# A change to a kernel

A Trainium2 kernel in raw Bass. Each change is traced through the code before it is run; then its result is given, and at the end why.

## The inputs

From the reference program:

~~~python
D_MODEL = 1024
BATCH = 1
SEQ = 512
DEPTH = 1
DEC_BATCH = 8
DEC_SEQ = 1
PAST_LEN = 4096
PAGE_SIZE = 128
CHUNK_A = 128
A_WIDTH = D_MODEL
A_HEADS = 8
A_HEAD_DIM = A_WIDTH // A_HEADS
B_HEADS = 4
B_KEY_DIM = D_MODEL // 2
B_VAL_DIM = D_MODEL
B_HK = B_KEY_DIM // B_HEADS
B_HV = B_VAL_DIM // B_HEADS
GATE_RANK = 16
GATE_NORMALIZER = 16.0
CHUNK_B = 64
N_MEM = 256
C_HEADS = 4
C_WIDTH = D_MODEL
C_HD = C_WIDTH // C_HEADS
N_BRANCH = 3
EPS = 1e-6
IN_SIZES = (A_WIDTH, A_WIDTH, A_WIDTH, B_KEY_DIM, B_KEY_DIM, B_VAL_DIM, GATE_RANK,
            B_VAL_DIM, C_WIDTH, C_WIDTH, N_BRANCH * D_MODEL)
IN_COLS = sum(IN_SIZES)
kernel_name = "gated_parallel_gmlp_gla_memxattn_step"
_drawn_inputs = setup_inputs
def setup_inputs(seed: int = 0) -> dict:
    key = jax.random.key(seed)
    ks = jax.random.split(key, 24)
    f32 = jnp.float32
    nrm = lambda k, shape, sc: jax.random.normal(k, shape, f32) * sc
    return {
        "x_prompt": nrm(ks[0], (BATCH, SEQ, D_MODEL), 1.0),
        "x_sample": nrm(ks[1], (DEC_BATCH, DEC_SEQ, D_MODEL), 1.0),
        "state_gla": nrm(ks[2], (DEPTH, DEC_BATCH, B_HEADS, B_HK, B_HV), 0.5),
        "cache_mem_k": nrm(ks[3], (DEPTH, DEC_BATCH, N_MEM, C_HEADS, C_HD), 1.0),
        "cache_mem_v": nrm(ks[4], (DEPTH, DEC_BATCH, N_MEM, C_HEADS, C_HD), 1.0),
        "mem_prompt": nrm(ks[5], (BATCH, N_MEM, D_MODEL), 1.0),
        "g_norm": 1.0 + nrm(ks[6], (DEPTH, D_MODEL), 0.05),
        "w_in": nrm(ks[7], (DEPTH, D_MODEL, IN_COLS), D_MODEL ** -0.5),
        "b_gate": nrm(ks[8], (DEPTH, N_BRANCH * D_MODEL), 0.1),
        "w_s": nrm(ks[9], (DEPTH, A_HEADS, CHUNK_A, CHUNK_A), CHUNK_A ** -0.5),
        "b_s": 1.0 + nrm(ks[10], (DEPTH, A_HEADS, CHUNK_A), 0.1),
        "ln_v_g": 1.0 + nrm(ks[11], (DEPTH, A_WIDTH), 0.05),
        "ln_v_b": nrm(ks[12], (DEPTH, A_WIDTH), 0.05),
        "w_g_up": nrm(ks[13], (DEPTH, GATE_RANK, B_KEY_DIM), GATE_RANK ** -0.5),
        "b_g": nrm(ks[14], (DEPTH, B_KEY_DIM), 0.1),
        "gn_g": 1.0 + nrm(ks[15], (DEPTH, B_HV), 0.05),
        "g_mem": 1.0 + nrm(ks[16], (DEPTH, D_MODEL), 0.05),
        "w_mem_kv": nrm(ks[17], (DEPTH, D_MODEL, 2 * C_WIDTH), D_MODEL ** -0.5),
        "w_branch": nrm(ks[18], (DEPTH, N_BRANCH, A_WIDTH, D_MODEL), A_WIDTH ** -0.5),
        "w_out": nrm(ks[19], (DEPTH, D_MODEL, D_MODEL), D_MODEL ** -0.5),
        "g_final": 1.0 + nrm(ks[20], (D_MODEL,), 0.05),
    }
def setup_inputs(seed=0):
    import zlib
    import numpy as np
    out = dict(_drawn_inputs(seed))
    spreads = {}
    factors = {'b_gate': 3.911, 'b_s': 2.957, 'gn_g': 4.042, 'cache_mem_k': 3.839, 'cache_mem_v': 3.033}
    for name, (base, spread) in spreads.items():
        noise = np.random.default_rng([zlib.crc32(name.encode()), seed]).standard_normal(out[name].shape)
        drawn = base * np.exp(spread * noise) if base else spread * noise
        out[name] = __import__('jax').numpy.asarray(drawn.astype(out[name].dtype))
    for name, factor in factors.items():
        out[name] = (out[name] * factor).astype(out[name].dtype)
    return out
~~~

## The kernel

This version passes the check below. Parts that the changes do not touch are left out, as marked.

~~~python
from contextlib import ExitStack
import concourse.bass as bass
from concourse import mybir
ALU = mybir.AluOpType
ACT = mybir.ActivationFunctionType
F32 = mybir.dt.float32
F32R = mybir.dt.float32r
AX_X = mybir.AxisListType.X
P = 128
D = 1024
KT = D // P
T = 512
NT = T // P
B = 8
TT = T + B
HALF = TT // 2
MEM = 256
MT = MEM // P
BH, BK, BV = 4, 128, 256
# ... lines 20 to 22 left out
RANK = 16
SUB = 64
# ... lines 25 to 27 left out
TRI = 1.0 / 16.0
O_AU, O_AV, O_AZ = 0, D, 2 * D
O_QK = 3 * D
O_BV = O_QK + D
O_GD = O_BV + D
# ... lines 33 to 62 left out
def bass_gated_parallel_step(nc, x_prompt, x_sample, state_gla, cache_mem_k, cache_mem_v,
# ... lines 64 to 71 left out
    win = w_in[0]
# ... lines 73 to 80 left out
    with ExitStack() as ctx:
        def sb(name, shape, dt=F32):
            return ctx.enter_context(nc.sbuf_tensor(name, shape, dt))
        def overlay(*layouts):
            out = []
            for n, layout in enumerate(layouts):
                own = ExitStack()
                out.append([own.enter_context(nc.sbuf_tensor(*t)) for t in layout])
                if n < len(layouts) - 1:
                    own.close()
                else:
                    ctx.enter_context(own)
            return out
        sems = {}
        def sem(name):
            if name not in sems:
                sems[name] = ctx.enter_context(nc.semaphore(name))
            return sems[name]
        h_hi = sb("h_hi", [P, KT, TT], F32R)
        h_lo = sb("h_lo", [P, KT, TT], F32R)
        x_hi = sb("x_hi", [P, KT, TT], F32R)
        x_lo = sb("x_lo", [P, KT, TT], F32R)
        gate = sb("gate", [P, KT, TT])
# ... lines 104 to 107 left out
        w_lo = sb("w_lo", [P, 4, KT, P], F32R)
        stage = sb("stage", [P, 2, TT])
        (att, (tok,)) = overlay(
            [("k_hi", [P, 2, MEM], F32R), ("k_lo", [P, 2, MEM], F32R),
             ("v_hi", [P, MT, CD], F32R), ("v_lo", [P, MT, CD], F32R),
# ... lines 113 to 127 stand in the diff
        ksT = sb("ksT", [P, BH, B])
# ... lines 129 to 135 stand in the diff
        mv = small[:, 56:58]
        lstd = small[:, 58:59]
        lrst = small[:, 59:60]
        kss_last = small[:, 60:64]
        dstat = small[:, 64:70]
        eps_col = small[:, 70:71]
        def piece(base, at, shape):
            n = 1
            for s in shape:
                n *= s
            v = base[:, at:at + n]
            if len(shape) == 2:
                v = v.rearrange("p (a b) -> p a b", b=shape[1])
# ... lines 149 to 168 stand in the diff
        v_bc = [stage[:, :, :].rearrange("p s t -> p (s t)")[:, 0:D], work[:, 1792:1792 + D]]
        lng = piece(work, 0, (D,))
        lnb = piece(work, D, (D,))
        bs_bc = piece(work, 2 * D, (AH, P))
        mtmp = piece(work, 3 * D, (TT,))
        wsT = state[:, :, :].rearrange("p h v -> p (h v)").rearrange("p (h t) -> p h t", t=P)
        gate_flat = gate[:, :, :].rearrange("p k t -> p (k t)")
# ... lines 176 to 183 stand in the diff
        x_in = piece(t1_flat, 0, (NT, D))
        kc = piece(gate_flat, 0, (4, D))
        q_bc = piece(work, 0, (3, D))
        p32 = gate_flat[0:B * CH, 2 * D:2 * D + MEM]
        pz = piece(work, 3592, (MT, B, 2 * CH))
# ... lines 189 to 201 left out
        mm = ctx.enter_context(nc.psum_tensor("mm", [P, 2, 2, 512], F32))
        p45 = ctx.enter_context(nc.psum_tensor("p45", [P, 2, 512], F32))
        p67 = ctx.enter_context(nc.psum_tensor("p67", [P, 2, 512], F32))
        o_bank = [mm[:, n // 2, n % 2, :] for n in range(4)]
        p45_8 = p45[:, :, :].rearrange("p a (b c) -> p (a b) c", c=P)
# ... lines 207 to 214 stand in the diff
        hi_ready = sem("hi_ready")
        split_done = sem("split_done")
# ... lines 217 to 219 left out
        tr_used = sem("tr_used")
        stage_used = sem("stage_used")
        spilled = {n: [sem(f"{n}_spilled0"), sem(f"{n}_spilled1")] for n in ("K", "CQ")}
# ... lines 223 to 227 left out
        def _(sp):
# ... lines 229 to 238 left out
            for name in NAMES:
                def body(it, g):
                    for s in range(2):
                        wait(sp, split_done, g + 2 * s - 2)
                        src = source[name][:, bass.ds(it * 512 + 256 * s, 256)]
# ... lines 244 to 267 left out
        def _(pool):
            steps = [0]
            def link(*instructions):
                for ins in instructions:
                    ins.then_inc(sem("pool_link"), 1)
                steps[0] += len(instructions)
                pool.wait_ge(sem("pool_link"), steps[0])
            link(pool.memset(ident[:, :], 0.0), pool.memset(tri[:, :, :], TRI))
            pool.affine_select(out=ident[:, :], in_=ident[:, :], compare_op=ALU.not_equal, fill=1.0, base=0,
                               pattern=[[-1, P]], channel_multiplier=1).then_inc(sem("ident_ready"), 1)
            link(*[pool.affine_select(out=tri[:, a, :], in_=tri[:, a, :], compare_op=ALU.is_ge, fill=0.0, base=0,
                                      pattern=[[1, P]], channel_multiplier=-1) for a in range(2)])
# ... lines 280 to 290 stand in the diff
            pool.wait_ge(tr_used, KT)
            pool.dma_start(k_prompt[0, 0].rearrange("(n p) h d -> p n (h d)", p=P), tok[:, 0:2, :]).then_inc(sem("kv_stored"), 16)
# ... lines 293 to 296 left out
            for j in range(KT):
                pool.wait_ge(evac_done, first("CQ") + j + 1)
                pool.dma_start(scr_qT[:, j, :], stage[:, j % 2, 0:T]).then_inc(spilled["CQ"][j % 2], 16)
            def load_state(b):
                pool.dma_start(s_in[:, b % 4], state_gla[0, b].rearrange("h k v -> k h v")).then_inc(sem(f"ring_loaded{b % 4}"), 16)
            def load_sample_v(b):
                pool.dma_start(v_bc[b % 2], scr_v[b:b + 1, :].broadcast_to([P, D])).then_inc(sem(f"row_loaded{b % 2}"), 16)
            for n in range(NT):
                pool.wait_ge(sem("kv_done"), n + 1)
                load_state(n)
                if n == 2:
                    pool.wait_ge(sem("vs_stored"), 16)
# ... lines 309 to 315 stand in the diff
                if b + 2 < B:
                    load_sample_v(b + 2)
# ... lines 318 to 322 left out
            pool.wait_ge(sem("state_ready"), NT)
            pool.dma_start(st_prompt[0, 0].rearrange("h k v -> k h v"), state[:, :, :]).then_inc(sem("st_stored"), 16)
            pool.wait_ge(sem("dq_ready"), 1)
            pool.dma_start(scr_q, work[0:B, 2048:2048 + D]).then_inc(sem("dq_stored"), 16)
# ... lines 327 to 337 left out
            for i in range(B * MT):
# ... lines 339 to 343 left out
                src = cache_mem_k[0, i // 2].rearrange("(n p) h d -> p n (h d)", p=P)[:, i % 2, :]
# ... lines 345 to 357 left out
            def load_v(i):
                g, m, j = i // 8, i // 4 % 2, i % 4
                src = cache_mem_v[0, 4 * g + j].rearrange("(n p) h d -> p n (h d)", p=P)[:, m, :]
# ... lines 361 to 390 left out
        def _(act):
            A = nc.scalar.activation
            steps = [0]
            def link(*instructions):
                for ins in instructions:
                    ins.then_inc(sem("act_link"), 1)
                steps[0] += len(instructions)
                act.wait_ge(sem("act_link"), steps[0])
# ... lines 399 to 407 left out
            def mem_squares():
# ... lines 409 to 411 left out
                A(rstd[:, 5:5 + MT], ssq[:, 5:5 + MT], ACT.Sqrt, scale=1.0 / D, bias=eps_col[:, :]).then_inc(sem("rt_x"), 1)
            def mem_hi_part(k):
                act.wait_ge(sem("memT_done"), k + 1)
                A(x_hi[:, k, 0:MEM], x_bank(X_M + k), ACT.Copy, scale=gm1[:, k:k + 1]).then_inc(sem("memT_hi"), 1)
            def x_hi_part(u):
                k, c0 = (u - X_A, 0) if u < X_S else (u - X_B, HX)
                act.wait_ge(sem("xT_done"), u + 1)
                A(h_hi[:, k, c0:c0 + HX], x_bank(u), ACT.Copy, scale=gn1[:, k:k + 1]).then_inc(sem("xT_hi"), 1)
# ... lines 420 to 426 stand in the diff
            act.wait_ge(sem("eps_ready"), 1)
            link(A(lstd, eps_col, ACT.Sqrt))
            act.wait_ge(sem("x_loaded0"), 16)
            link(square(x0_in[:, 0, :], junk, 0))
            A(rstd[:, 0:1], ssq[:, 0:1], ACT.Sqrt, scale=1.0 / D, bias=eps_col[:, :]).then_inc(sem("rt_x"), 1)
            act.wait_ge(sem("x_rs"), 1)
            A(x0_in[:, 0, :], x0_in[:, 0, :], ACT.Copy, scale=rstd[:, 0:1]).then_inc(sem("x_n_act"), 1)
            act.wait_ge(sem("x_sq"), 1)
            A(rstd[:, 1:2], ssq[:, 1:2], ACT.Sqrt, scale=1.0 / D, bias=eps_col[:, :]).then_inc(sem("rt_x"), 1)
            act.wait_ge(sem("prm_T"), 1)
            A(prm[:, :], prm_bank, ACT.Copy).then_inc(sem("prm_ready"), 1)
# ... lines 438 to 442 left out
            hi(1, 1, 16)
# ... lines 444 to 450 stand in the diff
            A(rstd[0:B, NT:NT + 1], ssq[0:B, NT:NT + 1], ACT.Sqrt, scale=1.0 / D, bias=eps_col[0:B, :]).then_inc(sem("rt_x"), 1)
            hi(3, 3, 16)
            act.wait_ge(sem("x_rs"), 4)
            A(stok[:, :], stok[:, :], ACT.Copy, scale=rstd[0:B, NT:NT + 1]).then_inc(sem("xs_n"), 1)
            evac_first(0)
            act.wait_ge(sem("xsT_full"), 1)
            A(h_hi[:, :, T:TT], hs[:, :, :], ACT.Copy).then_inc(sem("xT_hi"), 1)
# ... lines 458 to 463 left out
            def evac_values(it, j, g):
# ... lines 465 to 467 left out
                cs = slice((4 * it + j - 1) * P, (4 * it + j + 1) * P)
                for n in range(MT):
                    A(tok[:, 2 + n, cs], mm[:, j // 2, n, 0:2 * P], ACT.Copy).then_inc(evac_done, 1)
            def evac_halves(name, it, j, g):
# ... lines 472 to 479 left out
                cs = bass.ds((it * 4 + j - 1) * P, 2 * P)
                A(tok[:, 0, cs], mm[:, 0, 1, 0:2 * P], f)
                A(tok[:, 1, cs], mm[:, 1, 1, 0:2 * P], f).then_inc(evac_done, 1)
            def evac(name, it, j, g):
# ... lines 484 to 492 left out
                src = mm[:, j % 2, :, 0:HALF]
# ... lines 494 to 525 left out
                else:
                    i = "ABC".index(name[1])
                    ins = A(out3(gate), src, ACT.Sigmoid, bias=bg1[:, i * KT + c:i * KT + c + 1])
                ins.then_inc(evac_done, 1)
            def hooks(name, c):
                if name == "QK" and c == 1:
                    mem_squares()
# ... lines 533 to 556 stand in the diff
                    decode_exp()
                if name == "AU" and 2 <= c <= NT + 2:
                    ln_root(c - 2)
                if name == "GA":
                    act.wait_ge(sem("mix_ready"), c + 1)
                    A(x_hi[:, c, :], t1[:, c, :], ACT.Copy).then_inc(sem("mix_hi"), 1)
                u = KT * (BLK[name] - BLK["CZ"]) + c
                if 0 <= u < 16:
                    h, step = divmod(u, 4)
# ... lines 566 to 571 left out
                    if step == 2:
                        att_out(h)
                    if u == KT - 1:
                        act.wait_ge(sem("ocz_ready"), 1)
# ... lines 576 to 608 stand in the diff
                if n >= 1:
                    gla_out_hi(n - 1)
                act.wait_ge(sem("o_done"), n + 1)
                for h in range(BH):
                    link(square(p67_4[:, h, :], on[:, h * BV:(h + 1) * BV], h))
                A(rstd[:, 0:BH], ssq[:, 0:BH], ACT.Sqrt, scale=1.0 / BV, bias=eps_col[:, :]).then_inc(sem("o_rt"), 1)
                act.wait_ge(sem("o_rs"), n + 1)
                for h in range(BH):
                    ins = A(on[:, h * BV:(h + 1) * BV], p67_4[:, h, :], ACT.Copy, scale=rden[:, h:h + 1])
                ins.then_inc(sem("on_ready"), 1)
# ... lines 619 to 631 stand in the diff
                A(rstd[:, 0:1], ssq[:, 0:1], ACT.Sqrt, scale=1.0 / BV, bias=eps_col[:, :]).then_inc(sem("so_rt"), 1)
                act.wait_ge(sem("so_rs"), 1)
                A(ons, p67[:, 0, 0:BV], ACT.Copy, scale=rden[:, 0:1]).then_inc(sem("ons_ready"), 1)
            def ln_root(n):
                rows = P if n < NT else B
                act.wait_ge(sem("ln_mv"), n + 1)
                A(lstd[0:rows, :], mv[0:rows, 1:2], ACT.Sqrt, bias=eps_col[0:rows, :]).then_inc(sem("ln_rt"), 1)
# ... lines 639 to 667 left out
            def out_hi(j):
                t = first("OUT") + j
                act.wait_ge(w_loaded[j % 4 // 2], 16 * (2 * BLK["OUT"] + j // 4 + 1))
                src = raw[:, j % 4 // 2, :, (j % 2) * P:(j % 2 + 1) * P]
# ... lines 672 to 700 left out
                    act.wait_ge(sem("params_loaded"), 32)
# ... lines 702 to 768 left out
        def _(pe):
            MM, TRP = nc.tensor.matmul, nc.tensor.transpose
# ... lines 771 to 837 left out
            def hooks(name, c):
                if name == "QK" and 3 <= c <= 6:
                    for k in (2 * c - 6, 2 * c - 5):
# ... lines 841 to 843 left out
                        for n in range(MT):
# ... lines 845 to 872 stand in the diff
                        ins = TRP(p45[:, 0, a * P:(a + 1) * P], ons[:, a * P:(a + 1) * P], ident[:, :])
# ... lines 874 to 890 left out
                if 0 <= u < 16:
                    h, step = divmod(u, 4)
                    if step == 0:
                        att_scores(h)
                    if step == 1:
# ... lines 896 to 898 left out
                        for m in range(MT):
                            for n in range(NT):
                                ins = TRP(p67[:, m, n * P:(n + 1) * P], prob[:, n, m * P:(m + 1) * P], ident[:, :])
# ... lines 902 to 925 stand in the diff
                pe.wait_ge(sem("ops_ready"), 2 * n + 2)
                for h in range(BH):
                    ins = MM(p67[0:SUB, 0, h * P:(h + 1) * P], e5[:, h, :], eb[:, h, :], start=True, stop=True)
                ins.then_inc(sem("sc_done"), 1)
            def gla_out(n):
                pe.wait_ge(sem("ssb_ready"), n + 1)
                if n >= 1:
                    pe.wait_ge(sem("state_ready"), n)
                for h in range(BH):
                    v = tok[:, n, h * BV:(h + 1) * BV]
                    if n >= 1:
                        MM(p67_4[:, h, :], eB[:, h, :], state[:, h, :], start=True, stop=False)
                    ins = MM(p67_4[:, h, :], ssb[:, h, :], v, start=(n == 0), stop=True)
                ins.then_inc(sem("o_done"), 1)
                for h in range(BH):
                    ins = MM(p45_4[:, h, :], ktk[:, h, :], tok[:, n, h * BV:(h + 1) * BV], start=True, stop=True)
                ins.then_inc(sem("kv_done"), 1)
            def gla_turn(n):
                pe.wait_ge(sem("on_ready"), n + 1)
                pe.wait_ge(sem("state_ready"), n + 1)
                for v in range(KT):
                    ins = TRP(p45_8[:, v, :], on[:, v * P:(v + 1) * P], ident[:, :])
                ins.then_inc(sem("onT_done"), 1)
            def sample_out(b):
                pe.wait_ge(sem("ss_ready"), BH * (b + 1))
                for h in range(BH):
                    ins = MM(p67[32 * h:32 * h + B, 0, 0:BV], qmask[:, h, b, :], s_in[:, b % 4, h, :],
                             start=(b == 0), stop=(b == B - 1), skip_group_check=True)
                ins.then_inc(sem("so_done"), 1)
# ... lines 955 to 1096 left out
                        x_turn(X_B + k)
                ins.then_inc(prod_done if a == 1 else sem("first_done"), 1)
# ... lines 1099 to 1106 stand in the diff
                if k == 4:
                    pe.wait_ge(sem("x_n"), 2)
# ... lines 1109 to 1117 left out
            for j in range(X_T):
                first_half(j, 1)
# ... lines 1120 to 1131 stand in the diff
                if name == "PB":
                    pe.wait_ge(sem("obs_ready"), 1)
# ... lines 1134 to 1152 left out
        def _(dve):
            V = nc.vector
            steps = [0]
            def link(ins):
                steps[0] += 1
                ins.then_inc(sem("dve_link"), 1)
                dve.wait_ge(sem("dve_link"), steps[0])
            def f32(x):
                return x.bitcast(F32)
# ... lines 1162 to 1167 left out
            def post(name, it, j, g):
                c = it * 4 + j
                cs = bass.ds(c * P, P)
                if name in TR:
                    dve.wait_ge(tr_done, c + (TR[name] + 1))
                    src = p45[:, j % 2, :].rearrange("p (n c) -> p n c", c=P)
# ... lines 1174 to 1195 left out
            def hooks(name, c):
                if name == "QK" and c == 1:
# ... lines 1198 to 1202 left out
                    for n in range(MT):
                        V.tensor_scalar(mem_in[:, n, :], mem_in[:, n, :], rstd[:, 5 + n:6 + n], None, ALU.mult).then_inc(sem("mem_n"), 1)
                if name == "QK" and 3 <= c <= 6:
                    dve.wait_ge(sem("prm_ready"), 1)
                    for k in (2 * c - 6, 2 * c - 5):
# ... lines 1208 to 1219 stand in the diff
                            V.reciprocal(rden[:, 0:BH], rstd[:, 0:BH]).then_inc(sem("o_rs"), 1)
                            if n >= 2:
# ... lines 1222 to 1242 stand in the diff
                    for a in range(2):
                        m = mz[:, a:KT:2, T:TT]
                        o = p45[:, 0, a * P:(a + 1) * P].rearrange("p (h c) -> p h c", c=32)[:, :, 0:B]
                        V.scalar_tensor_tensor(out=m, in0=o, scalar=gnc[:, a:a + 1], in1=m,
                                               op0=ALU.mult, op1=ALU.mult).then_inc(sem("obs_full"), 1)
                    dve.wait_ge(sem("obs_hi"), 1)
                    V.tensor_tensor(x_lo[:, :, T:TT], mz[:, :, T:TT], f32(x_hi[:, :, T:TT]), ALU.subtract).then_inc(sem("obs_ready"), 1)
                if name == "PB" and c == 1:
                    dve.wait_ge(sem("dq_T"), 1)
                    V.tensor_copy(work[0:B, 2048:2048 + D].rearrange("p (a b) -> p a b", a=2), p67[0:B, :, :]).then_inc(sem("dq_ready"), 1)
# ... lines 1253 to 1284 left out
                if 0 <= u < 16:
                    h, step = divmod(u, 4)
# ... lines 1287 to 1290 left out
                    if step == 1:
                        dve.wait_ge(sem("apT_hi"), h + 1)
                        V.tensor_tensor(pT_lo[:, :, :], p67[:, :, :], f32(pT_hi[:, :, :]), ALU.subtract).then_inc(sem("apT_lo"), 1)
                    if step == 2:
# ... lines 1295 to 1297 left out
                        V.tensor_tensor(tc, p45[:, :, :], tc, ALU.mult).then_inc(sem("oc_full"), 1)
                        n_hi = h + 1 if h < 2 else h + 2
                        dve.wait_ge(sem("oc_hi"), n_hi)
                        V.tensor_tensor(x_lo[:, 2 * h:2 * h + 2, 0:T], tc, f32(x_hi[:, 2 * h:2 * h + 2, 0:T]), ALU.subtract).then_inc(sem("oc_lo"), 1)
                    if u == KT - 1:
                        dve.wait_ge(evac_done, first("CZ") + KT)
# ... lines 1304 to 1313 stand in the diff
                dve.wait_ge(sem("exps"), 5 * n + 1)
                dve.wait_ge(evac_done, first("QK") + KT)
                V.scalar_tensor_tensor(out=eb, in0=q, scalar=Q_SCALE, in1=eb, op0=ALU.mult, op1=ALU.mult)
                dve.wait_ge(sem("exps"), 5 * n + 2)
                V.tensor_tensor(enb, k, enb, ALU.mult)
                dve.wait_ge(sem("exps"), 5 * n + 3)
                V.tensor_tensor(eBl, k, eBl, ALU.mult)
                dve.wait_ge(sem("exps"), 5 * n + 4)
                V.tensor_tensor(e5, k[:, :, 0:SUB], e5, ALU.mult).then_inc(sem("ops_ready"), 1)
                dve.wait_ge(sem("exps"), 5 * n + 5)
                V.scalar_tensor_tensor(out=eB, in0=q, scalar=Q_SCALE, in1=eB, op0=ALU.mult, op1=ALU.mult).then_inc(sem("ops_ready"), 1)
            def gla_masks(n):
                dve.wait_ge(sem("sc_done"), n + 1)
# ... lines 1327 to 1331 left out
                dve.wait_ge(sem("kv_done"), n + 1)
                if n == 0:
                    V.tensor_copy(state[:, :, :], p45_4).then_inc(sem("state_ready"), 1)
# ... lines 1335 to 1338 left out
                    ins.then_inc(sem("state_ready"), 1)
            def gla_full(n):
                dve.wait_ge(sem("onT_done"), n + 1)
                if n == 0:
                    dve.wait_ge(sem("params_loaded"), 32)
                    dve.wait_ge(evac_done, first("BZ") + KT)
                for a in range(2):
                    m = mz[:, a:KT:2, n * P:(n + 1) * P]
                    V.scalar_tensor_tensor(out=m, in0=p45_8[:, a:KT:2, :], scalar=gnc[:, a:a + 1], in1=m,
                                           op0=ALU.mult, op1=ALU.mult).then_inc(sem("ob_full"), 1)
            def gla_out_lo(n):
                dve.wait_ge(sem("ob_hi"), n + 1)
# ... lines 1351 to 1364 stand in the diff
                if b == 0:
                    dve.wait_ge(sem("egs_ready"), 1)
                    dve.wait_ge(sem("sqk_taken"), 1)
                else:
                    dve.wait_ge(sem("ss_ready"), BH * b)
                for h in range(BH):
                    V.tensor_scalar(tmp_kv[:, h, :], v_bc[b % 2][:, h * BV:(h + 1) * BV], ksT[:, h, b:b + 1], None, ALU.mult).then_inc(sem("tmp_kv"), 1)
                dve.wait_ge(sem(f"ring_loaded{s}"), 16 * (b // 4 + 1))
                for h in range(BH):
                    dve.wait_ge(sem("tmp_kv"), BH * b + h + 1)
                    V.scalar_tensor_tensor(out=s_in[:, s, h, :], in0=s_in[:, s, h, :], scalar=egs[:, h, b:b + 1],
                                           in1=tmp_kv[:, h, :], op0=ALU.mult, op1=ALU.add).then_inc(sem("ss_ready"), 1)
            def layer_norm(n):
                rows, r = (tok[:, n, :], P) if n < NT else (stok[:, :], B)
# ... lines 1379 to 1396 left out
                    dve.wait_ge(sem("params_loaded"), 32)
# ... lines 1398 to 1434 left out
            def out_lo(j):
                dve.wait_ge(hi_ready, first("OUT") + j + 1)
                src = raw[:, j % 4 // 2, :, (j % 2) * P:(j % 2 + 1) * P]
                cs = slice((j - 4) * P, (j - 3) * P)
                dst, top = (w_lo[:, j], w_hi[:, j]) if j < 4 else (x_lo[:, :, cs], x_hi[:, :, cs])
                V.tensor_tensor(dst, src, f32(top), ALU.subtract).then_inc(split_done, 1)
            def out_place(j):
                dve.wait_ge(tr_done, KT * len(TR) + j + 1)
                cs = slice(j * P, (j + 1) * P)
# ... lines 1444 to 1446 left out
            def out_add(n, half):
                g, cs = 2 * n + half, slice(512 * half, 512 * half + 512)
# ... lines 1449 to 1468 left out
            def out_stage():
# ... lines 1470 to 1481 left out
                out_scale(1, 6)
# ... lines 1483 to 1489 stand in the diff
            def x_root(rows, cols, roots):
                dve.wait_ge(sem("rt_x"), roots)
                V.reciprocal(rstd[0:rows, cols], rstd[0:rows, cols]).then_inc(sem("x_rs"), 1)
            def x_scale(n, c0, c1):
                V.tensor_scalar(x0_in[:, n, c0:c1], x0_in[:, n, c0:c1], rstd[:, n:n + 1], None, ALU.mult).then_inc(sem("x_n"), 1)
            def x_lo_part(u):
                k, c0 = (u - X_A, 0) if u < X_S else (u - X_B, HX)
                dve.wait_ge(sem("xT_hi"), u + 1)
                V.scalar_tensor_tensor(out=h_lo[:, k, c0:c0 + HX], in0=x_bank(u), scalar=gn1[:, k:k + 1],
                                       in1=f32(h_hi[:, k, c0:c0 + HX]), op0=ALU.mult, op1=ALU.subtract).then_inc(sem("xT_lo"), 1)
# ... lines 1500 to 1556 left out
def kernel(**inputs):
# ... lines 1558 to 1562 left out
    arrays, args = {}, []
    for name in _INS:
        a = _np.ascontiguousarray(inputs[name])
        arrays[f"in_{name}_dram"] = a
        args.append(nc.dram_tensor(f"in_{name}_dram", a.shape, _mybir.dt.from_np(a.dtype), kind="ExternalInput").ap())
    for i, (shape, dtype) in enumerate(_OUTS):
        dt = _mybir.dt.from_np(_np.dtype(dtype))
        args.append(nc.dram_tensor(f"out_{i}_dram", shape, dt, kind="ExternalOutput").ap())
# ... lines 1571 to 1573 left out
~~~

## The check

Each version is built for the chip and then run in the instruction-level simulator with its race detector on. The run must end, and the outputs must be finite and agree with the reference within bounds. A version can fail by a data race, a semaphore race, a deadlock, NaN or inf, wrong values, a read of memory that it has not written, or a refusal by the build. The simulator fills memory that was never written with NaN and refuses most reads of bytes that still belong to an earlier tile.

## Change 1, to the kernel above

~~~diff
--- before.py
+++ after.py
@@ -113,15 +113,15 @@
              ("pT_hi", [P, MT, T], F32R), ("pT_lo", [P, MT, T], F32R)],
             [("tok", [P, NT, D], F32)])
         k_hi, k_lo, v_hi, v_lo, pT_hi, pT_lo = att
-        ((gd_hi, gd_lo, gd_raw), (work,)) = overlay(
-            [("gd_hi", [P, KT, P], F32R), ("gd_lo", [P, KT, P], F32R), ("gd_raw", [P, KT, P], F32)],
+        ((gd_w,), (work,)) = overlay(
+            [("gd_w", [P, KT, RANK], F32)],
             [("work", [P, 3840], F32)])
         state = sb("state", [P, BH, BV])
         stok = sb("stok", [B, D])
         ident = sb("ident", [P, P])
         tri = sb("tri", [P, 2, P])
-        prm = sb("prm", [P, 42])
-        gn1, gm1, bg1, gnc = prm[:, 0:KT], prm[:, KT:2 * KT], prm[:, 2 * KT:5 * KT], prm[:, 5 * KT:42]
+        prm = sb("prm", [P, 46])
+        gn1, gm1, bg1, gnc, bgc = prm[:, 0:KT], prm[:, KT:2 * KT], prm[:, 2 * KT:5 * KT], prm[:, 5 * KT:42], prm[:, 42:46]
         small = sb("small", [P, 96])
         qsT = sb("qsT", [P, KT, B])
         hs = sb("hs", [P, KT, B])
@@ -129,7 +129,7 @@
         ocs = sb("ocs", [P, KT, B])
         w00 = sb("w00", [P, AH])
         ssq, rstd = small[:, 0:8], small[:, 8:16]
-        cols = small[:, 16:24].rearrange("p (h c) -> p h c", c=2)
+        total = small[:, 16:20].unsqueeze(2)
         e_last = small[:, 24:28]
         mx, nmx, den, rden = small[:, 28:32], small[:, 32:36], small[:, 36:40], small[:, 40:44]
         stats = small[:, 44:56].rearrange("p (a c) -> p a c", c=6)
@@ -149,20 +149,21 @@
             if len(shape) == 3:
                 v = v.rearrange("p (a b c) -> p a b c", b=shape[1], c=shape[2])
             return v
+        Q4 = TT // 4
         eb = piece(work, 0, (BH, P))
         enb = piece(work, 512, (BH, P))
         eB = piece(work, 1024, (BH, P))
         eBl = piece(work, 1536, (BH, P))
         e5 = piece(work, 2048, (BH, SUB))
-        gl = piece(work, 2304, (512,))
-        ktk = piece(work, 2816, (BH, P))
-        ssb = piece(work, 3328, (BH, P))
-        on = piece(work, 0, (D,))
+        ktk = piece(work, 3328, (BH, P))
+        block_mask = work[:, 2304:2304 + TT]
+        decay = gate[:, BH:2 * BH, :]
+        zabs = gate[:, 0:BH, :]
+        on = piece(work, 2304, (D,))
         tok_flat = tok[:, :, :].rearrange("p n d -> p (n d)")
         s_in = piece(tok_flat, 0, (4, BH, BV))
         junk, junk_v = tok_flat[:, 0:D], tok_flat[:, D:2 * D]
-        egs = piece(work, 0, (BH, B))
-        zs = piece(work, 32, (BH, B))
+        egs = hs[:, 0:BH, :]
         qmask = piece(work, 64, (BH, B, B))
         ons = piece(work, 512, (BV,))
         tmp_kv = piece(work, 768, (BH, BV))
@@ -176,8 +177,10 @@
         mz_flat = mz[:, :, :].rearrange("p k t -> p (k t)")
         t1_flat = t1[:, :, :].rearrange("p k t -> p (k t)")
         ws_raw = piece(gate_flat, 0, (AH, P))
-        w_up = gate[0:RANK + 1, 6, 0:512]
-        gdT = gate[0:RANK + 1, 7, :]
+        ssb = piece(gate_flat, 0, (BH, P))
+        state_flat = state[:, :, :].rearrange("p h v -> p (h v)")
+        w_up = state_flat[:, 0:512]
+        gdT = state_flat[:, 512:512 + Q4]
         mem_in = piece(gate_flat, 0, (MT, D))
         xs_in = mz_flat[0:B, 0:D]
         x0_in = piece(mz_flat, 0, (NT, D))
@@ -207,8 +210,9 @@
         p67_8 = p67[:, :, :].rearrange("p a (b c) -> p (a b) c", c=P)
         p45_4 = p45[:, :, :].rearrange("p a (b c) -> p (a b) c", c=256)
         p67_4 = p67[:, :, :].rearrange("p a (b c) -> p (a b) c", c=256)
-        prm_rows = stage[0:42, 1, 0:P]
-        prm_bank = mm[:, 1, 1, 0:42]
+        z_bank = [p45[:, 0, 0:2 * Q4], p45[:, 1, 0:2 * Q4], p67[:, 0, 0:2 * Q4], p67[:, 1, 0:2 * Q4]]
+        prm_rows = stage[0:46, 1, 0:P]
+        prm_bank = mm[:, 1, 1, 0:46]
         def x_bank(u):
             return (p45, p67)[u // 2 % 2][:, u % 2, 0:HX]
         w_loaded = [sem("w_loaded0"), sem("w_loaded1")]
@@ -280,11 +284,10 @@
             pool.memset(tri[0:SUB, 0, SUB:P], 0.0).then_inc(sem("tri_ready"), 1)
             pool.wait_ge(sem("x_rs"), 3)
             with nc.allow_non_contiguous_dma(reason="a row's first column and sixteen columns of a weight"):
-                pool.dma_start(gd_raw[:, :, :], win[:, O_GD:O_GD + P].rearrange("(k p) c -> p k c", p=P)).then_inc(sem("params_loaded"), 16)
+                pool.dma_start(gd_w[:, :, :], win[:, O_GD:O_GD + RANK].rearrange("(k p) c -> p k c", p=P)).then_inc(sem("params_loaded"), 16)
                 pool.dma_start(w00[:, :], w_s[0, :, 0, 0:1].rearrange("h o -> o h").broadcast_to([P, AH])).then_inc(sem("params_loaded"), 16)
-            pool.wait_ge(sem("memT_done"), KT)
-            pool.dma_start(gate[0:RANK, 6, 0:512], w_g_up[0]).then_inc(sem("up_loaded"), 16)
-            pool.dma_start(gate[RANK:RANK + 1, 6, 0:512], b_g[0:1, :]).then_inc(sem("up_loaded"), 16)
+            for at in range(0, P, 32):
+                pool.dma_start(w_up[at:at + RANK, :], w_g_up[0]).then_inc(sem("up_loaded"), 16)
             for j in range(KT):
                 pool.wait_ge(evac_done, first("K") + j + 1)
                 pool.dma_start(scr_kT[:, j, :], stage[:, j % 2, 0:MEM]).then_inc(spilled["K"][j % 2], 16)
@@ -309,7 +312,7 @@
                     for s in range(2):
                         pool.wait_ge(spilled["CQ"][s], 16 * KT // 2)
                     load_sample_v(0)
-            pool.wait_ge(sem("state_ready"), NT)
+            pool.wait_ge(sem("onT_done"), NT)
             load_sample_v(1)
             for b in range(B):
                 pool.wait_ge(sem("ss_ready"), BH * (b + 1))
@@ -420,7 +423,7 @@
             def evac_first(j):
                 act.wait_ge(sem("first_done"), j + 1)
                 A(t1[:, j, 0:HX], mm[:, j % 2, j // 2, 0:HX], ACT.Copy).then_inc(sem("first_evac"), 1)
-            for at, src in ((0, g_norm), (KT, g_mem), (2 * KT, b_gate), (5 * KT, gn_g)):
+            for at, src in ((0, g_norm), (KT, g_mem), (2 * KT, b_gate), (5 * KT, gn_g), (42, b_g)):
                 rows = src[0].rearrange("(k p) -> k p", p=P)
                 act.dma_start(prm_rows[at:at + rows.shape[0], :], rows).then_inc(sem("start_loaded"), 16)
             act.dma_start(stok[:, :], x_sample.rearrange("b t d -> (b t) d")).then_inc(sem("start_loaded"), 16)
@@ -444,7 +447,7 @@
             act.wait_ge(sem("x_loaded2"), 16)
             link(square(x0_in[:, 2, :], junk, 2))
             hi(2, 2, 16)
-            act.wait_ge(sem("start_loaded"), 80)
+            act.wait_ge(sem("start_loaded"), 96)
             link(square(stok[:, :], junk[0:B, :], NT))
             act.wait_ge(sem("x_sq"), 2)
             A(rstd[:, 2:4], ssq[:, 2:4], ACT.Sqrt, scale=1.0 / D, bias=eps_col[:, :]).then_inc(sem("rt_x"), 1)
@@ -533,24 +536,23 @@
                 if name == "QK" and 3 <= c <= 6:
                     mem_hi_part(2 * c - 6)
                     mem_hi_part(2 * c - 5)
-                if name == "K" and c == 0:
-                    act.wait_ge(sem("params_loaded"), 32)
-                    A(gd_hi[:, :, :], gd_raw[:, :, :], ACT.Copy).then_inc(sem("gd_hi_ready"), 1)
                 if name == "V" and c == 0:
-                    act.wait_ge(sem("gd_ones"), 1)
                     act.wait_ge(sem("gd_done"), 1)
-                    A(gdT[0:RANK, :].rearrange("p (a b) -> p a b", a=2), p67[0:RANK, :, 0:HALF], ACT.Copy).then_inc(sem("gdT_ready"), 1)
+                    for i in range(4):
+                        rows = slice(32 * i, 32 * i + RANK)
+                        ins = A(gdT[rows, :], p67[rows, 0, 0:Q4], ACT.Copy)
+                    ins.then_inc(sem("gdT_ready"), 1)
                 q = KT * (BLK[name] - BLK["BZ"]) + c
-                if 4 <= q <= 20:
-                    n, step = divmod(q - 4, 4)
-                    if step == 0:
-                        gla_gate(n)
-                    if step == 1 and n < NT:
-                        gla_exps(n)
-                if name == "GB" and c == 4:
+                if 0 <= q <= 1:
+                    gla_abs(q)
+                if q == 1:
+                    gla_logs()
+                if 4 <= q < 4 + 3 * NT and q % 3 == 1:
+                    gla_exps((q - 4) // 3)
+                if name == "GB" and c == 1:
                     gla_out_hi(NT - 1)
-                    sample_gates()
-                if name == "AZ" and c == 6:
+                    A(egs, decay[:, :, T:TT], ACT.Exp, scale=TRI).then_inc(sem("egs_ready"), 1)
+                if name == "AZ" and c == 3:
                     act.wait_ge(sem("obs_full"), 2)
                     A(x_hi[:, :, T:TT], mz[:, :, T:TT], ACT.Copy).then_inc(sem("obs_hi"), 1)
                 if name == "AU" and c == 2:
@@ -576,33 +578,38 @@
                         A(x_hi[:, :, T:TT], t1[:, :, T:TT], ACT.Copy).then_inc(sem("oc_hi"), 1)
             def before_evac(name, c):
                 q = KT * (BLK[name] - BLK["BZ"]) + c
-                if 8 <= q <= 20 and q % 4 == 0:
-                    gla_norm(q // 4 - 2)
-                if name == "AZ" and c == 6:
+                if 7 <= q <= 16 and q % 3 == 1:
+                    gla_norm((q - 7) // 3)
+                if name == "AZ" and c == 3:
                     sample_norm()
                 u = KT * (BLK[name] - BLK["CZ"]) + c
                 if u == 0:
                     att_hi(0)
-            def gla_gate(n):
-                if n >= NT:
-                    return
-                act.wait_ge(sem("z_done"), n + 1)
-                link(A(gl, p67[:, 0, :], ACT.Abs))
-                link(A(gl, gl, ACT.Exp, scale=-1.0))
-                A(gl, gl, ACT.Ln, bias=1.0).then_inc(sem("zln"), 1)
+            def gla_abs(a):
+                act.wait_ge(sem("z_done"), a + 1)
+                for h in range(BH):
+                    A(zabs[:, h, 2 * Q4 * a:2 * Q4 * (a + 1)], z_bank[h], ACT.Abs, bias=bgc[:, h:h + 1]).then_inc(sem("z_abs"), 1)
+            def gla_logs():
+                act.wait_ge(sem("z_abs"), 2 * BH)
+                link(A(zabs, zabs, ACT.Exp, scale=-1.0))
+                A(zabs, zabs, ACT.Ln, bias=1.0).then_inc(sem("zln"), 1)
             def gla_exps(n):
-                act.wait_ge(sem("cum_done"), n + 1)
-                link(A(cols, p67_4[:, :, 63:256:192], ACT.Copy))
-                A(eb, p67_4[:, :, 0:P], ACT.Exp).then_inc(sem("exps"), 1)
-                A(enb, p67_4[:, :, 0:P], ACT.Exp, scale=-1.0).then_inc(sem("exps"), 1)
-                for h in range(BH):
-                    ins = A(eBl[:, h, :], p67_4[:, h, P:256], ACT.Exp, scale=-1.0, bias=cols[:, h, 1:2])
-                ins.then_inc(sem("exps"), 1)
-                for h in range(BH):
-                    ins = A(e5[:, h, :], p67_4[:, h, 0:SUB], ACT.Exp, scale=-1.0, bias=cols[:, h, 0:1])
-                ins.then_inc(sem("exps"), 1)
-                A(e_last, cols[:, :, 1], ACT.Exp)
-                A(eB, p67_4[:, :, P:256], ACT.Exp).then_inc(sem("exps"), 1)
+                cs = slice(n * P, (n + 1) * P)
+                act.wait_ge(sem("summed"), BH)
+                if n >= 1:
+                    act.wait_ge(sem("sc_done"), n)
+                A(eb, decay[:, :, cs], ACT.Exp, scale=TRI).then_inc(sem("exps"), 1)
+                A(enb, decay[:, :, cs], ACT.Exp, scale=-TRI).then_inc(sem("exps"), 1)
+                act.wait_ge(sem("args"), 3 * n + 1)
+                A(eBl, eBl, ACT.Exp, scale=TRI).then_inc(sem("exps"), 1)
+                act.wait_ge(sem("args"), 3 * n + 2)
+                A(e5, e5, ACT.Exp, scale=TRI).then_inc(sem("exps"), 1)
+                act.wait_ge(sem("args"), 3 * n + 3)
+                if n >= 1:
+                    act.wait_ge(sem("state_ready"), n)
+                A(e_last.unsqueeze(2), total, ACT.Exp, scale=TRI)
+                A(eB[:, :, 0:SUB], decay[:, :, n * P:n * P + SUB], ACT.Exp, scale=TRI)
+                A(eB[:, :, SUB:P], eB[:, :, SUB:P], ACT.Exp, scale=TRI).then_inc(sem("exps"), 1)
             def gla_norm(n):
                 if n < 0:
                     return
@@ -619,13 +626,6 @@
             def gla_out_hi(n):
                 act.wait_ge(sem("ob_full"), 2 * (n + 1))
                 A(x_hi[:, :, n * P:(n + 1) * P], mz[:, :, n * P:(n + 1) * P], ACT.Copy).then_inc(sem("ob_hi"), 1)
-            def sample_gates():
-                act.wait_ge(sem("sz_done"), 1)
-                link(A(zs, p67[:, 0, 0:BH * B].rearrange("p (h b) -> p h b", b=B), ACT.Abs))
-                link(A(zs, zs, ACT.Exp, scale=-1.0))
-                A(zs, zs, ACT.Ln, bias=1.0).then_inc(sem("szln"), 1)
-                act.wait_ge(sem("szg"), 1)
-                A(egs, egs, ACT.Exp, scale=TRI).then_inc(sem("egs_ready"), 1)
             def sample_norm():
                 act.wait_ge(sem("so_done"), B)
                 link(square(p67[:, 0, 0:BV], ons, 0))
@@ -845,28 +845,16 @@
                             ins = TRP(x_bank(X_M + k)[:, n * P:(n + 1) * P], mem_in[:, n, k * P:(k + 1) * P], ident[:, :])
                         ins.then_inc(sem("memT_done"), 1)
                 q = KT * (BLK[name] - BLK["BZ"]) + c
-                if 4 <= q <= 20:
-                    n, step = divmod(q - 4, 4)
-                    if step == 0:
-                        if n >= 1:
-                            gla_turn(n - 1)
-                        if n < NT:
-                            gla_z(n)
-                    elif step == 1:
-                        gla_cum(n)
-                    elif step == 2:
-                        gla_scores(n)
-                    else:
-                        gla_out(n)
-                if name == "GB" and c == 4:
-                    for h in range(BH):
-                        ins = MM(p67[:, 0, h * B:(h + 1) * B], w_up[:, h * P:(h + 1) * P], gdT[:, T:TT], start=(h == 0), stop=(h == BH - 1), skip_group_check=True)
-                    ins.then_inc(sem("sz_done"), 1)
-                if name == "GB" and c >= 6:
-                    sample_out(c - 6)
-                if name == "AZ" and c <= 5:
-                    sample_out(c + 2)
-                if name == "AZ" and c == 6:
+                if 0 <= q <= 1:
+                    gla_z(q)
+                if 5 <= q <= 16:
+                    n, step = divmod(q - 5, 3)
+                    (gla_scores, gla_out, gla_turn)[step](n)
+                if name == "GB" and c >= 3:
+                    sample_out(c - 3)
+                if name == "AZ" and c <= 2:
+                    sample_out(c + 5)
+                if name == "AZ" and c == 3:
                     pe.wait_ge(sem("ons_ready"), 1)
                     pe.wait_ge(sem("ob_full"), 2 * NT)
                     for a in range(2):
@@ -902,24 +890,24 @@
                         ins.then_inc(sem("apT_done"), 1)
                     if step == 2:
                         att_pv(h)
-            def gla_z(n):
-                if n == 0:
+            def gla_z(a):
+                if a == 0:
                     pe.wait_ge(sem("gdT_ready"), 1)
-                    pe.wait_ge(sem("up_loaded"), 32)
+                    pe.wait_ge(sem("up_loaded"), 64)
                     pe.wait_ge(tr_used, TR["BV"] + KT)
                 else:
-                    pe.wait_ge(sem("on_ready"), n)
-                MM(p67[:, 0, :], gdT[:, n * P:(n + 1) * P], w_up, start=True, stop=True).then_inc(sem("z_done"), 1)
-            def gla_cum(n):
-                pe.wait_ge(sem("gl_ready"), n + 1)
-                pe.wait_ge(sem("tri_ready"), 1)
-                for h in range(BH):
-                    ins = MM(p67_4[:, h, :], gl[:, h * P:(h + 1) * P], tri[:, :, :], start=True, stop=True)
-                ins.then_inc(sem("cum_done"), 1)
+                    pe.wait_ge(sem("z_used"), BH)
+                for i in range(2):
+                    rows = slice(32 * (2 * a + i), 32 * (2 * a + i) + RANK)
+                    for h in range(BH):
+                        ins = MM(z_bank[h][:, i * Q4:(i + 1) * Q4], w_up[rows, h * P:(h + 1) * P], gdT[rows, :],
+                                 start=True, stop=True, skip_group_check=True)
+                ins.then_inc(sem("z_done"), 1)
             def gla_scores(n):
                 pe.wait_ge(sem("ops_ready"), 2 * n + 1)
                 if n >= 1:
                     pe.wait_ge(sem("ob_full"), 2 * n)
+                    pe.wait_ge(sem("on_ready"), n)
                 for h in range(BH):
                     TRP(p45[:, 0, h * P:(h + 1) * P], eBl[:, h, :], ident[:, :])
                     MM(p45[:, 1, h * P:(h + 1) * P], enb[:, h, :], eb[:, h, :], start=True, stop=True)
@@ -1099,8 +1087,8 @@
             pe.wait_ge(sem("tri_ready"), 1)
             for _ in range(8):
                 MM(mm[:, 0, 1, 0:2 * P], ident[:, :], tri[:, :, :], start=True, stop=True)
-            pe.wait_ge(sem("start_loaded"), 80)
-            TRP(prm_bank, prm_rows, ident[0:42, 0:42]).then_inc(sem("prm_T"), 1)
+            pe.wait_ge(sem("start_loaded"), 96)
+            TRP(prm_bank, prm_rows, ident[0:46, 0:46]).then_inc(sem("prm_T"), 1)
             pe.wait_ge(sem("x_n_act"), 1)
             pe.wait_ge(sem("x_n"), 1)
             for k in range(6):
@@ -1120,12 +1108,12 @@
             for name in NAMES[:-1]:
                 if name == "V":
                     pe.wait_ge(sem("xT_lo"), X_M)
-                    pe.wait_ge(sem("gd_split"), 1)
+                    pe.wait_ge(sem("params_loaded"), 32)
                     for k in range(KT):
-                        for wp, xp in ((gd_hi, h_lo), (gd_lo, h_hi), (gd_hi, h_hi)):
-                            for a in range(2):
-                                ins = MM(p67[:, a, 0:HALF], wp[:, k, :], xp[:, k, a * HALF:(a + 1) * HALF],
-                                         start=(k == 0 and xp is h_lo), stop=(k == KT - 1 and wp is gd_hi and xp is h_hi))
+                        for xp in (h_lo, h_hi):
+                            for i in range(4):
+                                ins = MM(p67[32 * i:32 * i + RANK, 0, 0:Q4], gd_w[:, k, :], xp[:, k, i * Q4:(i + 1) * Q4].bitcast(F32),
+                                         start=(k == 0 and xp is h_lo), stop=(k == KT - 1 and xp is h_hi), skip_group_check=True)
                     ins.then_inc(sem("gd_done"), 1)
                 if name == "BV":
                     pe.wait_ge(sem("gdT_ready"), 1)
@@ -1208,12 +1196,13 @@
                         dve.wait_ge(sem("memT_hi"), k + 1)
                         V.scalar_tensor_tensor(out=x_lo[:, k, 0:MEM], in0=x_bank(X_M + k), scalar=gm1[:, k:k + 1],
                                                in1=f32(x_hi[:, k, 0:MEM]), op0=ALU.mult, op1=ALU.subtract).then_inc(sem("memT_lo"), 1)
-                if name == "K" and c == 0:
-                    dve.wait_ge(sem("gd_hi_ready"), 1)
-                    V.tensor_tensor(gd_lo[:, :, :], gd_raw[:, :, :], f32(gd_hi[:, :, :]), ALU.subtract).then_inc(sem("gd_split"), 1)
                 q = KT * (BLK[name] - BLK["BZ"]) + c
-                if 4 <= q <= 20:
-                    n, step = divmod(q - 4, 4)
+                if 0 <= q <= 1:
+                    gla_min(q)
+                if q == 2:
+                    gla_sums()
+                if 4 <= q <= 16:
+                    n, step = divmod(q - 4, 3)
                     if step == 0:
                         if n >= 1:
                             dve.wait_ge(sem("o_rt"), n)
@@ -1222,21 +1211,20 @@
                                 gla_out_lo(n - 2)
                             gla_full(n - 1)
                         if n < NT:
-                            gla_gates(n)
+                            gla_args(n)
+                            gla_ops(n)
                     elif step == 1:
-                        gla_ops(n)
-                    elif step == 2:
                         gla_masks(n)
                     else:
                         gla_state(n)
-                if name == "GB" and c == 4:
+                if name == "GB" and c == 1:
                     gla_out_lo(NT - 1)
                     sample_prepare()
-                if name == "GB" and c >= 5:
-                    sample_state(c - 5)
-                if name == "AZ" and c <= 4:
-                    sample_state(c + 3)
-                if name == "AZ" and c == 6:
+                if name == "GB" and c >= 2:
+                    sample_state(c - 2)
+                if name == "AZ" and c <= 1:
+                    sample_state(c + 6)
+                if name == "AZ" and c == 3:
                     dve.wait_ge(sem("so_rt"), 1)
                     V.reciprocal(rden[:, 0:1], rstd[:, 0:1]).then_inc(sem("so_rs"), 1)
                     dve.wait_ge(sem("onsT_done"), 1)
@@ -1304,10 +1292,36 @@
                         V.tensor_tensor(t1[:, :, T:TT], t1[:, :, T:TT], ocs[:, :, :], ALU.mult).then_inc(sem("ocz_ready"), 1)
                         dve.wait_ge(sem("oc_hi"), 3)
                         V.tensor_tensor(x_lo[:, :, T:TT], t1[:, :, T:TT], f32(x_hi[:, :, T:TT]), ALU.subtract).then_inc(sem("oc_lo"), 1)
-            def gla_gates(n):
-                dve.wait_ge(sem("zln"), n + 1)
-                V.scalar_tensor_tensor(out=gl, in0=p67[:, 0, :], scalar=0.0, in1=gl, op0=ALU.min,
-                                       op1=ALU.subtract).then_inc(sem("gl_ready"), 1)
+            def gla_min(a):
+                if a == 0:
+                    dve.wait_ge(sem("gd_done"), 1)
+                    link(V.memset(block_mask, 1.0))
+                    link(V.memset(block_mask[:, 0:T:SUB], 0.0))
+                    link(V.memset(block_mask[:, T:TT], 0.0))
+                for h in range(BH):
+                    dve.wait_ge(sem("z_abs"), BH * a + h + 1)
+                    V.tensor_scalar(decay[:, h, 2 * Q4 * a:2 * Q4 * (a + 1)], z_bank[h], bgc[:, h:h + 1], 0.0,
+                                    ALU.add, ALU.min).then_inc(sem("z_used"), 1)
+            def gla_sums():
+                dve.wait_ge(sem("zln"), 1)
+                dve.wait_ge(sem("z_used"), 2 * BH)
+                for h in range(BH):
+                    link(V.tensor_tensor(decay[:, h, :], decay[:, h, :], zabs[:, h, :], ALU.subtract))
+                    V.tensor_tensor_scan(out=decay[:, h, :], data0=block_mask, data1=decay[:, h, :], initial=0.0,
+                                         op0=ALU.mult, op1=ALU.add).then_inc(sem("summed"), 1)
+            def gla_args(n):
+                t0 = n * P
+                first_sum, last_sum = decay[:, :, t0 + SUB - 1:t0 + SUB], decay[:, :, t0 + P - 1:t0 + P]
+                low, high = decay[:, :, t0:t0 + SUB], decay[:, :, t0 + SUB:t0 + P]
+                dve.wait_ge(sem("summed"), BH)
+                if n >= 1:
+                    dve.wait_ge(sem("kv_done"), n)
+                    dve.wait_ge(sem("exps"), 5 * n)
+                link(V.tensor_tensor(total, first_sum, last_sum, ALU.add))
+                V.tensor_tensor(eBl[:, :, 0:SUB], total.broadcast_to([P, BH, SUB]), low, ALU.subtract)
+                V.tensor_tensor(eBl[:, :, SUB:P], last_sum.broadcast_to([P, BH, SUB]), high, ALU.subtract).then_inc(sem("args"), 1)
+                V.tensor_tensor(e5, first_sum.broadcast_to([P, BH, SUB]), low, ALU.subtract).then_inc(sem("args"), 1)
+                V.tensor_tensor(eB[:, :, SUB:P], high, first_sum.broadcast_to([P, BH, SUB]), ALU.add).then_inc(sem("args"), 1)
             def gla_ops(n):
                 q = t1[:, 0:BH, n * P:(n + 1) * P]
                 k = t1[:, BH:2 * BH, n * P:(n + 1) * P]
@@ -1351,14 +1365,11 @@
                 s = slice(n * P, (n + 1) * P)
                 V.tensor_tensor(x_lo[:, :, s], mz[:, :, s], f32(x_hi[:, :, s]), ALU.subtract)
             def sample_prepare():
-                dve.wait_ge(sem("sz_done"), 1)
+                dve.wait_ge(sem("onT_done"), NT)
                 link(V.memset(qmask.rearrange("p h b c -> p (h b c)"), 0.0))
                 V.tensor_scalar(qmask.rearrange("p h b c -> p h (b c)")[:, :, 0:B * B:B + 1], t1[:, 0:BH, T:TT], Q_SCALE, None,
                                 ALU.mult)
                 V.tensor_copy(ksT[:, :, :], t1[:, BH:2 * BH, T:TT]).then_inc(sem("sqk_taken"), 1)
-                dve.wait_ge(sem("szln"), 1)
-                V.scalar_tensor_tensor(out=egs, in0=p67[:, 0, 0:BH * B].rearrange("p (h b) -> p h b", b=B), scalar=0.0,
-                                       in1=zs, op0=ALU.min, op1=ALU.subtract).then_inc(sem("szg"), 1)
             def sample_state(b):
                 s = b % 4
                 dve.wait_ge(sem(f"row_loaded{b % 2}"), 16 * (b // 2 + 1))
@@ -1483,7 +1494,6 @@
                 out_add(1, 1)
                 out_last(1, 5)
             V.memset(eps_col, EPS).then_inc(sem("eps_ready"), 1)
-            V.memset(gdT, 1.0).then_inc(sem("gd_ones"), 1)
             def x_square(n):
                 V.tensor_tensor_reduce(junk_v, x0_in[:, n, :], x0_in[:, n, :], 1.0, 0.0, ALU.mult, ALU.add,
                                        ssq[:, n:n + 1]).then_inc(sem("x_sq"), 1)
~~~

### Trace

1. Hunks in order.
- Overlay: `gd_hi/gd_lo/gd_raw` become `gd_w` [128,8,16] fp32, still under `work`. `prm` grows to 46 columns, `bgc` = 42:46.
- `cols` becomes `total` = `small[16:20]`.
- `Q4` = 130. `ktk` moves to `work[3328:3840]`, `on` to `work[2304:3328]`, `block_mask` = `work[2304:2824]`, `zabs` = `gate[:,0:4]`, `decay` = `gate[:,4:8]`, `egs` = `hs[:,0:4]`.
- `ssb` moves to `gate_flat[0:512]`; `w_up` and `gdT` to `state_flat[0:512]` and `[512:642]`.
- `z_bank`: four banks of `p45`, `p67`, 260 columns each; `prm_rows`, `prm_bank` 46.
- Pool: four `w_up` loads, `memT_done` wait dropped; `load_sample_v(1)` waits `onT_done`.
- ACT: fifth parameter load, `start_loaded` 96; new schedule; `gla_abs`, `gla_logs`, new `gla_exps`; `sample_gates` removed.
- PE: new schedule; `gla_z` rewritten, `gla_cum` removed; `gla_scores` waits `on_ready`; gate matmul into four column tiles.
- DVE: `gla_min`, `gla_sums`, `gla_args`; `sample_prepare` waits `onT_done`; `gd_ones` memset removed.

2. Counts. `start_loaded`: five rows loads plus `stok` = 6×16 = 96, the full total. `b_g` has 512/128 = 4 rows, at 42:46. `up_loaded`: 4×16 = 64, full total. `exps` still 5 per n, `args` 3 per n, `z_abs` and `z_used` 8, `summed` 4. All waits match these totals.

3. Gate matmul. Output `p67[32i:32i+16, 0, 0:130]`, four groups in four quadrants of one bank, each with its own `start`. The Trainium skill (PSUM — Partial Sum Buffer) states that groups in different quadrants of a bank are independent, so no group clears another. ACT copies to `gdT[rows]` after `gd_done`, partitions 32i..32i+15 on both sides. `gd_w` is read after `params_loaded` ≥ 32. `block_mask` lies at byte 9216 of `work`, `gd_w` ends at byte 512, and `gla_min(0)` waits `gd_done` besides.

4. `gla_z(a)` by hand. a = 0: i = 0 uses `rows` 0:16, i = 1 uses 32:48. a = 1: 64:80, then 96:112. Both operands start at the same partition, which sets the row tile: 0, 32, 64, 96. The issue order for a = 0 is (row 0 → banks 0,1,2,3, columns 0:130), then (row 32 → banks 0,1,2,3, columns 130:260). Every output covers 128 partitions (`w_up[rows, h*P:(h+1)*P]` has 128 columns), so all four quadrants of each bank. Is anything between the row-0 write and the row-32 write of `z_bank[0]`? The loop holds no wait; the single `ins.then_inc(sem("z_done"), 1)` follows the eighth matmul. The same PSUM page says different row tiles may not access one bank at the same time, that software must synchronise them, and that two such writes into one bank × quadrant raise the collision error. The Trainium skill (TensorE: Matmul & The Clock Gate) gives matmuls program order in start and in end, but also has matmuls of different row groups running concurrently, a few ns apart. Start order and end order do not put the end of matmul 1 before the start of matmul 5. Three matmuls of row tile 0 stand between them, so overlap on the chip is not certain, yet no semaphore orders the pair. `skip_group_check=True` concerns accumulation groups by its name; the Trainium skill does not say more. The old `gla_z` used one row tile (17 rows from partition 0). This is a new unordered same-bank pair: a bank conflict, eight pairs over a = 0, 1.

5. Readers of `z_bank`. DVE `gla_min` reads bank h after `z_abs` ≥ 4a+h+1, so ACT has finished with that bank; ACT is meanwhile on bank h+1. PE a = 1 waits `z_used` ≥ 4, which follows both readers. `gla_z(0)` waits `tr_used` for `p45` and `p67`, `gdT_ready` for `gdT` and ACT's earlier read of `p67`. `gla_scores(0)` rewrites the banks after `ops_ready` ≥ 1, which DVE posts after `gla_sums` waited `z_used` ≥ 8. Ordered.

6. Values. Column i×130 of pass a is token (2a+i)×130, matching `2*Q4*a` in `zabs` and `decay`; tokens 0..519 are all written. min(z+b,0) − ln(1+exp(−|z+b|)) is the log-sigmoid. The mask is 0 at 0, 64, …, 448 and at 512..519, so the scan restarts per 64-block and per sample. n = 2: `first_sum` column 319, `last_sum` 383; `total` is their sum, `eB` high half adds `first_sum`, `eBl` low half uses `total`. `TRI` enters as the Exp scale. Exp(+cum/16) for `enb` spans 64 steps as before. `total` is read after `link`; `decay` after `summed` ≥ 4.

7. `state` holds `w_up` and `gdT`. First `state` write is `gla_state(0)` after `kv_done` ≥ 1, which PE posts long after `gla_z(1)`. The `w_up` DMAs have no earlier printed user of `state`. `ssb` overwrites `zabs` in `gla_masks(0)`, after `sc_done`, hence after `summed` ≥ 4; `decay` begins at `gate_flat[2080]`, clear of `ssb`.

8. Reuse in `work`. `on` covers `block_mask`: `gla_norm(0)` waits `o_done` ≥ 1, downstream of `summed`. `gla_exps(n)` writes `eb`, `enb` after `sc_done` ≥ n; DVE's multiplies of round n−1 precede `ops_ready`, which precedes `sc_done`. `gla_args(n)` writes `eBl`, `e5`, `eB` after `kv_done` ≥ n and `exps` ≥ 5n. `e_last` waits `state_ready` ≥ n. `gla_norm(n)` rewrites `on` after `o_done` ≥ n+1, and PE issued `gla_turn(n−1)` earlier; `gla_scores(n)` waits `ob_full` ≥ 2n, which follows `onT_done`. `v_bc[1]` = `work[1792:2816]` overlaps `on`, covered by `onT_done` ≥ 4.

9. Schedule. DVE q = 4: args(0), ops(0); ACT q = 4: exps(0); PE q = 5, 6, 7: scores, out, turn; ACT before evac q = 7: norm(0), needing `o_rs` from DVE q = 7, which needs only `o_rt`. Last round: PE 14, 15, 16; ACT norm(3) at 16; DVE full(3) at 16. The waits inside one round form no cycle; where hooks sit against the projection loop is in lines left out.

10. `gate` against the "GB" evacuation. `first("BZ")` is q = 0; "GB" c = 1 follows q = 16, so "GB" starts at q = 16 at the earliest, two blocks on. `ssb` (gate slot 0) is last read by `gla_out(3)`, and `gla_norm(3)` waits `o_done` ≥ 4 before the evac at q = 16. `egs` reads `decay` (slots 4..7) at c = 1, ahead of the sigmoid writes at c = 4..7 on the same engine; the waits of `evac` are left out. `NAMES` is left out too, so what fills the block between is not shown.

11. Weighing. Counts, values and the cross-engine reuse close on printed lines. The one place that does not close is step 4: two row tiles writing the same PSUM bank and quadrants with no wait between them, first in `gla_z(0)`. It is met before the unseen points of steps 9 and 10. The three matmuls in between leave a real chance that the check accepts queue order. The forecast is a data race in the form of a PSUM bank conflict between the row-0 and row-32 matmuls into `z_bank[h]`.

Verdict before the run: it fails with a data race (chance of passing: 42 in 100).

### Result

The version failed with a data race.

~~~text
PsumBankConflict: PSUM bank conflict (core 0): PE WRITE(p45) and the earlier PE WRITE(p45) both use PSUM bank 4, partitions 0-31, and nothing orders them: the earlier instruction is PE instruction #1370 and engine PE is only synchronized with PE instructions through #1321. PSUM collision: two Tensor Engine matmuls from different row tiles (stationary operands at SBUF partitions 0 and 32, tiling mode 32x128) write the same PSUM bank quadrant (partitions 0-127 and 0-127) without ordering. The PE array runs different row tiles of one tiling mode concurrently; on trn2 this is NRT error 1004 (PSUM_COLLISION) at 4 or more fp32 columns per matmul and silently wrong sums at 1-2 columns.
Prior Instruction I-3339 :  PE Matmult wait:S[tr_used]>=16 out=[dt.float32@p45_set:[[1024, 128], [1, 130]]] in=[dt.float32@state_set+512:[[1024, 16], [1, 130]], dt.float32@state_set:[[1024, 16], [1, 128]]] start_tensor_calc=True stop_tensor_calc=True tile_size=(32, 128) tile_position=(0, 0) 
Current Instruction I-3343 :  PE Matmult out=[dt.float32@p45_set+130:[[1024, 128], [1, 130]]] in=[dt.float32@state_set+33280:[[1024, 16], [1, 130]], dt.float32@state_set+32768:[[1024, 16], [1, 128]]] start_tensor_calc=True stop_tensor_calc=True tile_size=(32, 128) tile_position=(32, 0) 
~~~

## Trying a fix

Step 4 found this fault: the message's `p45` writes, tile positions (0, 0) and (32, 0), are the `z_bank[0]` matmuls of `gla_z(0)` at `i` = 0 and 1. The repair must supply a completion wait between the two row tiles in each pass.

~~~diff
--- before.py
+++ after.py
@@ -900,8 +900,10 @@
                 for i in range(2):
                     rows = slice(32 * (2 * a + i), 32 * (2 * a + i) + RANK)
+                    if i == 1:
+                        pe.wait_ge(sem("z_half"), a + 1)
                     for h in range(BH):
                         ins = MM(z_bank[h][:, i * Q4:(i + 1) * Q4], w_up[rows, h * P:(h + 1) * P], gdT[rows, :],
                                  start=True, stop=True, skip_group_check=True)
-                ins.then_inc(sem("z_done"), 1)
+                    ins.then_inc(sem("z_half" if i == 0 else "z_done"), 1)
             def gla_scores(n):
                 pe.wait_ge(sem("ops_ready"), 2 * n + 1)
~~~

The fourth matmul of the first row tile posts a new semaphore, and PE waits for 1 in pass 0 and 2 in pass 1 before the second row tile. Matmuls complete in order, so all four banks are covered. `z_done` still reaches 2, and `z_used` orders the passes. The wait depends only on earlier PE work, so it adds no cycle. The main risk is a fault hidden by the first one, in the reuse of `gate` or `state` or in left-out hooks. Chance of passing: 77 in 100.

The patched version passed the check.

The run confirms that one completion wait per pass removes the conflict and that no second fault shows; the patched version was not run on a chip. The patch cures the fault and keeps the four row tiles, giving up the overlap between the two in one pass. "The repair must supply a completion wait" is too strict: issuing both halves from one row tile would also do. The forecast's risk in left-out hooks was a guess.

## Why change 1 failed

The deciding rule is in the message and on the PSUM page that step 4 cites: matmuls of different row tiles of one tiling mode may not write one bank × quadrant unless software orders them. Before the change, `gla_z` read 17 rows from partition 0, so each pass was one matmul from one row tile. The rule is the chip's own; whether this pair overlaps in time there, with three matmuls between, was not run.

The trace in hindsight. Step 4 decided it. One slip, without effect: step 6 says "Exp(+cum/16) for `enb`"; the code has `scale=-TRI`, so exp(−cum/16).

The result settles step 11's doubt: the check does not accept queue order with three matmuls between. It also shows that `skip_group_check=True`, which step 4 read from its name alone, does not lift this check.

Steps 9 and 10 rested on left-out lines (`NAMES`, the waits of `evac`). The patched version leaves that schedule unchanged and passed, so the simulator accepts it. The trace named no second fault, and none showed.

To carry over. When a change slices matmul operands at SBUF partitions 0, 32, 64, 96, list row tile, PSUM bank and output quadrants for each matmul. The wait may be direct, as with `z_half`, or run through another engine, as with `z_used` between the passes.
